# A change to a kernel

A Trainium2 kernel in raw Bass. Each change is traced through the code before it is run; then its result is given, and at the end why.

## The inputs

From the reference program:

~~~python
D_MODEL = 1024
BATCH = 1
SEQ = 2048
DEPTH = 1
MIX_WIDTH = D_MODEL
GLA_HEADS = 4
GLA_DV = (MIX_WIDTH // 2) // GLA_HEADS
GLA_DK = GLA_DV // 2
GLA_GATE_RANK = 16
GLA_GATE_NORM = 16.0
GLA_CHUNK = 16
RET_HEADS = 4
RET_DK = (MIX_WIDTH // 2) // RET_HEADS
RET_DV = RET_DK
RET_CHUNK = 128
ROPE_BASE = 10000.0
N_EXPERTS = 32
TOP_K = 4
D_EXPERT = D_MODEL
SWIGLU_LIMIT = 7.0
SWIGLU_ALPHA = 1.702
EPS = 1e-6
GLA_QK = GLA_HEADS * GLA_DK
GLA_VW = GLA_HEADS * GLA_DV
RET_QK = RET_HEADS * RET_DK
RET_VW = RET_HEADS * RET_DV
MIX_IN = 2 * GLA_QK + 2 * GLA_VW + GLA_GATE_RANK + 2 * RET_QK + 2 * RET_VW
kernel_name = 'hymba_gla_retnet_moe_adaln'
_drawn_inputs = setup_inputs
def setup_inputs(seed: int = 0) -> dict:
    key = jax.random.key(seed)
    ks = jax.random.split(key, 24)
    f32 = jnp.float32
    L, D, E, F = DEPTH, D_MODEL, N_EXPERTS, D_EXPERT
    nrm = lambda k, shape, fan: jax.random.normal(k, shape, f32) * (fan ** -0.5)
    x = jax.random.normal(ks[0], (BATCH, SEQ, D), f32)
    c = jax.random.normal(ks[1], (BATCH, D), f32)
    positions = (jnp.arange(SEQ, dtype=jnp.int32)[None, :]
                 + jax.random.randint(ks[2], (BATCH, 1), 0, 1024, dtype=jnp.int32))
    return {
        'x': x,
        'c': c,
        'positions': positions,
        'w_ada': nrm(ks[3], (L, D, 6 * D), D),
        'b_ada': 0.02 * jax.random.normal(ks[4], (L, 6 * D), f32),
        'norm1': 1.0 + 0.05 * jax.random.normal(ks[5], (L, D), f32),
        'w_in': nrm(ks[6], (L, D, MIX_IN), D),
        'w_gk2': nrm(ks[7], (L, GLA_GATE_RANK, GLA_QK), GLA_GATE_RANK),
        'b_gk': 0.1 * jax.random.normal(ks[8], (L, GLA_QK), f32),
        'gla_onorm': 1.0 + 0.05 * jax.random.normal(ks[9], (L, GLA_DV), f32),
        'ret_onorm': 1.0 + 0.05 * jax.random.normal(ks[10], (L, RET_DV), f32),
        'w_out': nrm(ks[11], (L, MIX_WIDTH, D), MIX_WIDTH),
        'norm2': 1.0 + 0.05 * jax.random.normal(ks[12], (L, D), f32),
        'w_router': nrm(ks[13], (L, D, E), D),
        'b_router': 0.01 * jax.random.normal(ks[14], (L, E), f32),
        'w_gu': nrm(ks[15], (L, E, D, 2 * F), D),
        'b_gu': 0.02 * jax.random.normal(ks[16], (L, E, 2 * F), f32),
        'w_down': nrm(ks[17], (L, E, F, D), F),
        'b_down': 0.02 * jax.random.normal(ks[18], (L, E, D), f32),
        'norm_f': 1.0 + 0.05 * jax.random.normal(ks[19], (D,), f32),
    }
def setup_inputs(seed=0):
    import zlib
    import numpy as np
    out = dict(_drawn_inputs(seed))
    spreads = {}
    factors = {'b_router': 2.673, 'b_gu': 6.905, 'b_down': 8.0}
    for name, (base, spread) in spreads.items():
        noise = np.random.default_rng([zlib.crc32(name.encode()), seed]).standard_normal(out[name].shape)
        drawn = base * np.exp(spread * noise) if base else spread * noise
        out[name] = __import__('jax').numpy.asarray(drawn.astype(out[name].dtype))
    for name, factor in factors.items():
        out[name] = (out[name] * factor).astype(out[name].dtype)
    return out
~~~

## The kernel

This version passes the check below. Parts that the changes do not touch are left out, as marked.

~~~python
from contextlib import ExitStack
import numpy as np
import concourse.bass as bass
from concourse import mybir
P = 128
F32 = mybir.dt.float32
F32R = mybir.dt.float32r
I32 = mybir.dt.int32
ALU = mybir.AluOpType
ACT = mybir.ActivationFunctionType
AX_X = mybir.AxisListType.X
D = 1024
S = 2048
NT = S // P
KD = D // P
N = 512
EPS = 1e-6
GH, GDK, GDV, RANK = 4, 64, 128, 16
RH, RDK = 4, 128
# ... lines 20 to 27 left out
E = 32
TOPK = 4
GT = 3
HALF, HR = GT, P // 2
# ... lines 32 to 36 left out
PIECES = 4
SK = KD // PIECES
RAW = 2 * PIECES
FIELDS = 7
LIMIT = 7.0
# ... lines 42 to 44 left out
class Kit:
    def __init__(self, nc, ctx, phase):
        self.nc, self.ctx, self.phase, self.signals = nc, ctx, phase, []
    def sb(self, name, shape, dt=F32):
        return self.ctx.enter_context(self.nc.sbuf_tensor(f"{self.phase}_{name}", shape, dt))
# ... lines 50 to 54 left out
    def sems(self, names):
        return [self.sem(n) for n in names.split()]
# ... lines 57 to 59 left out
class Steps:
    def __init__(self, eng, sem, per_turn=0):
        self.eng, self.sem, self.per_turn, self.base, self.n = eng, sem, per_turn, 0, 0
    def turn(self, i):
        self.base, self.n = i * self.per_turn, 0
    def __call__(self, ins, wait=True):
        ins.then_inc(self.sem, 1)
# ... lines 67 to 124 left out
    at, n = {}, 0
    for name, a in parts.items():
        at[name] = (n, a.shape[1])
# ... lines 128 to 131 left out
GAMMA_TILE = [float(np.exp(P * np.log(1.0 - 2.0 ** (-5.0 - h)))) for h in range(RH)]
def phase_modulation(nc, k, A, keep):
# ... lines 134 to 143 left out
    HALF = RDK // 2
# ... lines 145 to 147 left out
    acc = k.ps("acc", [P, 2, N])
    turned = k.ps("turned", [P, N])
    pos_in, pos_ready, pos_turned, angle_step, angle_ready, sin_done = k.sems(
# ... lines 151 to 156 left out
    c_in, b_in, const_in, exp_done, dve_step, row_ready, row_turned = k.sems(
        "c_in b_in const_in exp_done dve_step row_ready row_turned")
    silu_ready, acc_full, acc_read, scale_ready = k.sems("silu_ready acc_full acc_read scale_ready")
    zero_set, ssq_done, root_done = k.sems("zero_set ssq_done root_done")
# ... lines 161 to 165 left out
    with nc.Block() as block:
# ... lines 167 to 175 left out
        def _(act):
# ... lines 177 to 183 left out
            act.dma_start(b[:], row(A["b_ada"][:, 0:2 * D])).then_inc(b_in, 16)
# ... lines 185 to 189 left out
            nc.scalar.activation(rs[:], ssq[:], ACT.Sqrt, scale=1.0 / D, bias=keep["const"]("eps")).then_inc(root_done, 1)
# ... lines 191 to 196 left out
        def _(pool):
# ... lines 198 to 207 left out
            pool.dma_start(keep["h2"][S:ROWS, :].rearrange("r (a n) -> r a n", n=P),
                           zeros.to_broadcast([P, D // P, P])).then_inc(zero_out, 16)
# ... lines 210 to 213 left out
        def _(dve):
# ... lines 215 to 225 left out
            def evacuate(n):
# ... lines 227 to 231 left out
                nc.vector.tensor_tensor(out[:, cols], acc[:, n % 2], b[:, n * N:(n + 1) * N], ALU.add).then_inc(acc_read, 1)
# ... lines 233 to 274 left out
def phase_projection(nc, k, A, keep):
# ... lines 276 to 292 left out
    MODS, PIECES = 4, 2
# ... lines 294 to 297 left out
    piece_used, mod_full, mod_b_in, mod_ready, mod_out = k.sems("piece_used mod_full mod_b_in mod_ready mod_out")
    post_step, post_done = k.sems("post_step post_done")
# ... lines 300 to 302 left out
    acc = k.ps("acc", [P, 2, N])
    racc = k.ps("racc", [P, N])
    sq_done, dve_step, h_ready, t_done, hi_done, lo_done = k.sems(
        "sq_done dve_step h_ready t_done hi_done lo_done")
    whi_done, wlo_done, mm_done, acc_read, r_done, r_read, rank_in, rank_set, rhi_done, rlo_done = k.sems(
# ... lines 308 to 313 left out
    with nc.Block() as block:
# ... lines 315 to 362 left out
        def _(act):
# ... lines 364 to 373 left out
            def square(half, i):
# ... lines 375 to 379 left out
                nc.scalar.activation(rs[:, i % 2:i % 2 + 1], ssq[:, i % 2:i % 2 + 1], ACT.Sqrt, scale=1.0 / D,
                                     bias=keep["const"]("eps")).then_inc(sq_done, 1)
# ... lines 382 to 387 left out
            def evacuate(half, c, i):
                act.wait_ge(mm_done, (half * NC_IN + c) * HT + i + 2)
                act.wait_ge(out_done[i % 2], ((half * NC_IN + c) * (HT // 2) + i // 2 + 1) * 16)
                if c in (C_Q, C_K):
                    scale = keep["xi_zeta"][:, 0:RH] if c == C_Q else keep["xi_zeta"][:, RH:2 * RH]
                    for h in range(RH):
                        cols = slice(h * RDK, (h + 1) * RDK)
                        ins = nc.scalar.activation(stage[:, i % 2, cols], acc[:, i % 2, cols], ACT.Identity,
                                                   scale=scale[:, h:h + 1])
                    ins.then_inc(acc_read, 1)
# ... lines 398 to 429 left out
        def _(sp):
            with sp.Fori(0, 2) as half:
                for c in range(NC_IN):
# ... lines 433 to 439 left out
                    for b in range(2 if c == 0 else 0):
                        sp.wait_ge(r_read, half * 2 + b + 2)
                        sp.dma_start(keep["glr"][:, bass.ds((half * 2 + b) * N, N)], glr_stage[:]).then_inc(glr_out, 16)
# ... lines 443 to 446 left out
        def _(dve):
# ... lines 448 to 475 left out
            for half in range(2):
# ... lines 477 to 487 left out
                def mod_piece(m, s):
                    q = m * KD + s
                    dve.wait_ge(piece_in[s % PIECES], ((half * MODS + m) * (KD // PIECES) + s // PIECES + 1) * 16)
                    if s == 0:
                        ins = nc.vector.tensor_scalar(mod_sum[:], w_ada[:, 0], keep["silu"][:, 0:1], None, ALU.mult)
                    else:
                        dve.wait_ge(piece_used, half * MODS * KD + q)
                        ins = nc.vector.scalar_tensor_tensor(out=mod_sum[:], in0=w_ada[:, s % PIECES],
                                                             scalar=keep["silu"][:, s:s + 1], in1=mod_sum[:],
                                                             op0=ALU.mult, op1=ALU.add)
                    ins.then_inc(piece_used, 1)
# ... lines 499 to 589 left out
def phase_mixer(nc, k, A, keep):
# ... lines 591 to 604 left out
    w_out_in, g1_in, w_gated, w_hi_done, w_lo_done = k.sems("w_out_in g1_in w_gated w_hi_done w_lo_done")
# ... lines 606 to 617 left out
    R = k.sb("ret_state", [P, RH, RDK])
# ... lines 619 to 624 left out
    glr_in, glr_set, setup_dma, pool_set, wait_carrier = k.sems("glr_in glr_set setup_dma pool_set wait_carrier")
# ... lines 626 to 632 left out
        at, width = CONST_AT[name]
# ... lines 634 to 638 left out
    with nc.Block() as block:
        @block.sync
        def _(sp):
# ... lines 642 to 649 left out
            def load_early(t, u):
# ... lines 651 to 653 left out
                sp.dma_start(early[:, u, 0:N], proj_t[:, bass.ds(t, 1), 0:N]).then_inc(early_in[u], 16)
                sp.dma_start(early[:, u, N:3 * N], proj_t[:, bass.ds(t, 1), C_RQ:C_RQ + 2 * N]).then_inc(early_in[u], 16)
            def load_values(t, u):
# ... lines 657 to 659 left out
                sp.dma_start(late[:, u, GV:GV + N], proj_t[:, bass.ds(t, 1), C_GV:C_GV + N]).then_inc(values_in[u], 16)
                sp.dma_start(late[:, u, RK:RK + 2 * N], proj_t[:, bass.ds(t, 1), C_RK:C_RK + 2 * N]).then_inc(values_in[u], 16)
            def load_gates(t, u):
                sp.wait_ge(ev["out"], t + 1)
                sp.sem_inc(wait_carrier, 1)
                sp.dma_start(late[:, u, GG:GG + N], proj_t[:, bass.ds(t, 1), C_GG:C_GG + N]).then_inc(gates_in[u], 16)
                sp.dma_start(late[:, u, RG:RG + N], proj_t[:, bass.ds(t, 1), C_RG:C_RG + N]).then_inc(gates_in[u], 16)
            def store(t, u):
                sp.wait_ge(ev["out"], t + 3)
                sp.sem_inc(wait_carrier, 1)
                sp.dma_start(o_t[:, bass.ds(t + 1, 1)], o_out[:, u]).then_inc(o_done[u], 16)
# ... lines 671 to 696 left out
        def _(pool):
# ... lines 698 to 703 left out
            def low_rank(t):
                pool.wait_ge(ev["z"], t + 2)
                nc.gpsimd.tensor_copy(glr[:], glr_t[:, bass.ds(t * P, P)]).then_inc(ev["glr"], 1)
            def k_up(t, u, j):
                pool.wait_ge(early_in[u], (j + 1) * 32)
                pool.wait_ge(ev["exps"], t + 3)
                pool.wait_ge(ev["gu"], t + 1)
                nc.gpsimd.tensor_tensor(kup[:, u], early[:, u, C_GK:C_GK + GH * GDK], eb[:, u, 2 * P:4 * P],
                                        ALU.mult).then_inc(ev["kup"], 1)
            def gate_weights(u, j):
# ... lines 714 to 717 left out
                nc.gpsimd.tensor_tensor(at, at, g1[:, bass.ds(c, 1)], ALU.mult).then_inc(w_gated, 1)
# ... lines 719 to 732 left out
        def _(act):
            load_ln_exp(nc)
            def logs(t):
# ... lines 736 to 741 left out
                nc.scalar.activation(az_l[:], az_e[:], ACT.Ln, bias=const("ones")[:, 0:1]).then_inc(ev["ln"], 1)
# ... lines 743 to 762 left out
            def roots(t):
                act.wait_ge(ev["red"], t + 3)
                act.wait_ge(ev["sqg"], t + 3)
                nc.scalar.activation(lnv[:], var[:], ACT.Ln, scale=1.0 / GDV, bias=const("eps")).then_inc(ev["lnv"], 1)
# ... lines 767 to 769 left out
            def gla_out(t, u):
# ... lines 771 to 775 left out
                for h in range(GH):
                    ins = nc.scalar.activation(sq[:, h], oc[:, u, h], ACT.Square, accum_out=var[:, h:h + 1])
                ins.then_inc(ev["sqg"], 1)
# ... lines 779 to 810 left out
        def _(dve):
# ... lines 812 to 820 left out
            def differences(t):
# ... lines 822 to 828 left out
                for c in range(NSUB):
                    ref = c * SUB + SUB // 2 - 1
                    ins = nc.vector.tensor_tensor(dk[:, :, kfrom[c]:kfrom[c] + kcols[c]], bp[:, :, 0:kcols[c]],
                                                  bp[:, :, ref:ref + 1].to_broadcast([P, PAIR, kcols[c]]), ALU.subtract)
                ins.then_inc(ev["d"], 1)
# ... lines 834 to 853 left out
            def output(t, u, j):
# ... lines 855 to 857 left out
                for h in range(2 * GH):
                    gate = (GG if h < GH else RG - GH * GDV) + h * GDV
                    ins = nc.vector.scalar_tensor_tensor(out=o_out[:, u, h * GDV:(h + 1) * GDV], in0=oc[:, u, h],
                                                         scalar=r8[:, h:h + 1], in1=late[:, u, gate:gate + GDV],
                                                         op0=ALU.mult, op1=ALU.mult)
                ins.then_inc(ev["out"], 1)
            def step(i, u, j):
# ... lines 865 to 867 left out
                for c in range(NSUB):
                    cols = slice(c * SUB, (c + 1) * SUB)
                    ins = nc.vector.tensor_tensor(
                        sg[0:kcols[c], :, cols], heads(b_gs[:], GH)[0:kcols[c], :, cols],
                        const("causal_scaled")[0:kcols[c], cols].unsqueeze(1).to_broadcast([kcols[c], GH, SUB]), ALU.mult)
                ins.then_inc(ev["sg"], 1)
# ... lines 874 to 882 left out
                dve.wait_ge(ev["gu"], now)
                dve.wait_ge(ev["go"], now)
                for h in range(GH):
                    pr, rows = h // 2, slice((h % 2) * GDK, (h % 2 + 1) * GDK)
                    cols = slice((h % 2) * GDV, (h % 2 + 1) * GDV)
                    ins = nc.vector.scalar_tensor_tensor(
                        out=St[rows, pr, cols], in0=St[rows, pr, cols], scalar=eb[rows, u, (pr + 1) * P - 1:(pr + 1) * P],
                        in1=b_gu[rows, pr * 2 * GDV + cols.start:pr * 2 * GDV + cols.stop], op0=ALU.mult, op1=ALU.add)
                ins.then_inc(ev["gS"], 1)
                dve.wait_ge(ev["ru"], now)
                dve.wait_ge(ev["ro"], now)
                for h in range(RH):
                    ins = nc.vector.scalar_tensor_tensor(out=R[:, h], in0=R[:, h], scalar=GAMMA_TILE[h],
                                                         in1=b_ru[:, h * RDK:(h + 1) * RDK], op0=ALU.mult, op1=ALU.add)
                ins.then_inc(ev["rR"], 1)
# ... lines 898 to 918 left out
        def _(pe):
# ... lines 920 to 946 left out
            def step(i, u, j):
# ... lines 948 to 989 left out
                mm.then_inc(ev["gu"], 1)
# ... lines 991 to 1003 left out
def routing_programs(nc, k, A, keep):
# ... lines 1005 to 1036 left out
    acc, tp, tq = k.ps("acc", [P, 2, N]), k.ps("tp", [P, KD, P]), k.ps("tq", [P, KD, P])
    names = ("x2a rkr t1 ohi olo mma mm x2 sq lnv rs h2 t2 h2t lg lgs ex W mask rk wt wtc bd yi rec stored").split()
    ev = {n: k.sem("ev_" + n) for n in names}
    setup_dma, pool_set, dve_step, h2_out, place_out, empty_set, empty_out = k.sems(
# ... lines 1041 to 1043 left out
    first_in, first_hi, first_lo, bd_gated, bd_hi, bd_lo = k.sems("first_in first_hi first_lo bd_gated bd_hi bd_lo")
    wait_carrier, table_ready, table_t = k.sems("wait_carrier table_ready table_t")
# ... lines 1046 to 1053 left out
    def sync(sp):
        def load_o(i, u):
            sp.wait_ge(ev["t1"], i + 1)
            sp.dma_start(o[:, u], o_t[:, bass.ds(i + 1, 1)]).then_inc(o_in[u], 16)
        def load_x(i, u):
            sp.wait_ge(ev["x2"], i + 1)
            sp.dma_start(x[:, u], x_t[:, bass.ds(i, 1)]).then_inc(x_in[u], 16)
# ... lines 1061 to 1071 left out
        def store_y(t, u):
            sp.wait_ge(ev["yi"], t + 3)
            sp.sem_inc(wait_carrier, 1)
            for half in range(2):
                sp.dma_start(y_t[half][:, bass.ds(t, 1)], yi[:, u, half * N:(half + 1) * N]).then_inc(y_out[u], 16)
# ... lines 1077 to 1112 left out
    def scalar(act):
# ... lines 1114 to 1127 left out
        def step(i, u, j):
# ... lines 1129 to 1132 left out
            nc.scalar.activation(lnv[:], ssq[:], ACT.Ln, scale=1.0 / D, bias=const("eps")).then_inc(ev["lnv"], 1)
# ... lines 1134 to 1142 left out
            act.dma_start(h2_t[:, bass.ds(i, 1)], h2[:]).then_inc(h2_out, 16)
            act.wait_ge(ev["t2"], now)
            act.wait_ge(ev["lg"], last)
            for b in range(2):
                ins = nc.scalar.copy(h2T[:, 4 * b:4 * b + 4], tq[:, 4 * b:4 * b + 4])
            ins.then_inc(ev["h2t"], 1)
# ... lines 1149 to 1153 left out
            nc.scalar.activation(ex[:], lg[:], ACT.Exp, bias=neg[:]).then_inc(ev["ex"], 1)
# ... lines 1155 to 1162 left out
    def vector(dve):
# ... lines 1164 to 1167 left out
        SETUP, BEFORE, PER = own.n + 1, 15, 25
        def setup():
# ... lines 1170 to 1174 left out
            lo = slice(E, 2 * E)
            nc.vector.tensor_tensor(bd3[lo], bd[lo], bd3[lo], ALU.subtract).then_inc(bd_lo, 1)
# ... lines 1177 to 1185 left out
        def residual(t, u, j, c):
# ... lines 1187 to 1189 left out
            nc.vector.tensor_tensor(x2[:, u, cols], acc[:, c], x[:, u, cols], ALU.add).then_inc(ev["x2" if c else "x2a"], 1)
# ... lines 1191 to 1289 left out
        number, expert = const("number"), col[:, 1:2]
# ... lines 1291 to 1302 left out
        one = sel[:, 0:1]
# ... lines 1304 to 1324 left out
    def tensor(pe):
# ... lines 1326 to 1332 left out
        def product(t, u, c, s0=0, s1=KD):
# ... lines 1334 to 1336 left out
            for s in range(s0, s1):
                at = c * GH + s % GH
                mm = split_product(nc, acc[:, c], ohi[:, u, s], olo[:, u, s], w_hi[:, s // GH, at], w_lo[:, s // GH, at],
# ... lines 1340 to 1342 left out
        def step(i, u, j):
# ... lines 1344 to 1368 left out
            nc.tensor.matmul(sm[:, E:2 * E], const("before"), mask[:], start=True, stop=True)
# ... lines 1370 to 1397 left out
        nc.tensor.matmul(sm[:, E:2 * E], tT[:], const("before")[0:E, 0:E], start=True, stop=True)
        nc.tensor.matmul(sm[:, 2 * E:3 * E], hT[:], const("before")[0:E, 0:E], start=True, stop=True).then_inc(table_t, 1)
# ... lines 1400 to 1405 left out
def expert_programs(nc, k, A, keep):
    const = keep["const"]
    NCH, NGU = 6, 4
    raw = pieces_of(keep["raw"])
    whi, wlo = ([keep["first"][:, part], keep["split"][:, part]] for part in range(2))
    ahi, alo = k.sb("a_hi", [P, SLOTS, KD, P], F32R), k.sb("a_lo", [P, GT, KD, P], F32R)
    bias = k.sb("bias", [P, 2 * D])
    g2 = k.sb("g2", [P, D])
    xs = k.sb("rows", [P, SLOTS, D])
    xhi, xlo = (keep["split"][:, part].rearrange("p s n -> p (s n)").rearrange("p (t s n) -> p t s n", t=SLOTS, s=KD)
# ... lines 1416 to 1422 stand in the diff
    word = k.sb("word", [1, NG + 1], I32)
    acc = k.ps("acc", [P, 5, N])
    tx = k.ps("tx", [P, 2, 4, P])
# ... lines 1426 to 1435 stand in the diff
    raw_in = [k.sem(f"raw_in{s}") for s in range(RAW)]
    gu_b = A["b_gu"].rearrange("o e n -> (o e) n")
# ... lines 1438 to 1444 stand in the diff
    def column(c):
        return (c % 2) * D + (c // 2) * N
    EXPERT, TILES, BEFORE, PLACE, COUNT, TOTAL, HALVES = range(FIELDS)
    WORD = 1 << 23
    def field(eng, g, f, most):
        return eng.value_load(table[0:1, bass.ds(g * FIELDS + f, 1)], min_val=0, max_val=most)
    def load_word(eng, g):
        return eng.value_load(word[0:1, bass.ds(g, 1)], min_val=0, max_val=WORD - 1)
    def full_tiles(w, shift=0):
        return (w >> shift) & (HALF_BIT - 1)
    def half_tiles(w, shift=0):
        return (w >> (shift + 2)) & 1
    def place_in(w, after=0):
        return ((w >> 14) + after).with_bounds(min_val=0, max_val=PLACES - 1)
    class Group:
        def __init__(self, eng, g):
            self.word = load_word(eng, g)
            self.T, self.H = full_tiles(self.word), half_tiles(self.word)
            self.nT, self.nH = full_tiles(self.word, 3), half_tiles(self.word, 3)
            self.U, self.nU = self.T + self.H, self.nT + self.nH
            self.before = (self.word >> 6) & 255
            self.g = g
        def has(self, t):
            return self.H > 0 if t == HALF else self.T > t
        def chunk_tile(self, c, t):
            if t == HALF:
                return self.before * NCH + self.U * (c + 1) + 1
            return self.before * NCH + self.U * c + (t + 2)
        def chunks_before(self, c):
            return self.before * NCH + self.U * c + 1
        def pair_tile(self, q, t):
            if t == HALF:
                return self.before * 2 + self.U * (q + 1) + 1
            return self.before * 2 + self.U * q + (t + 2)
        def turn(self, t):
            return self.before + self.H + t if t else self.before
        def landed(self, tiles):
            return (self.before + tiles) * 16 + 16
        def pieces(self, n):
            return self.g * (PIECES * NCH) + (n + RAW)
    def sync(sp):
        sp.wait_ge(rows_left, LEFT)
        sp.sem_inc(hi_done, PIECES)
        sp.sem_inc(lo_done, RAW + PIECES)
        sp.sem_inc(read_done, 1)
        sp.wait_ge(rows_in, 16)
        sp.dma_start(g2[:], keep["mods"][:, 3]).then_inc(g2_in, 16)
        sp.wait_ge(word_set, 1)
# ... lines 1493 to 1498 stand in the diff
                expert = field(sp, g, EXPERT, E - 1)
# ... lines 1500 to 1512 stand in the diff
    def gpsimd(pool):
        for s in (ta_done, alo_done, act_done):
            pool.sem_inc(s, 1)
        pool.sem_inc(tx_done, 1)
        def fetch_tile(t, rows=P):
            pool.indirect_dma_start(out=xs[0:rows, t], out_offset=None, in_=keep["h2"],
                                    in_offset=bass.IndirectOffsetOnAxis(ap=next_token[0:rows, t:t + 1], axis=0)
                                    ).then_inc(rows_in, 16)
        pool.wait_ge(rec_in, 16)
        nc.gpsimd.tensor_copy(next_token[:, 0:GT], rec[:, 0:GT, 0]).then_inc(next_set, 1)
        pool.wait_ge(next_set, 1)
        pool.sem_inc(wait_carrier, 1)
        fetch_tile(0)
        nc.gpsimd.memset(rec[:, PLACES:], S).then_inc(pad_set, 1)
        pool.wait_ge(pad_set, 1)
        nc.gpsimd.memset(xs[HR:P, HALF], 0.0).then_inc(pad_set, 1)
        nc.gpsimd.memset(act_row[HR:P, HALF], 0.0).then_inc(pad_set, 1)
        pool.wait_ge(rows_in, 16)
        pool.wait_ge(word_set, 1)
        first = full_tiles(load_word(pool, 0))
        for t in range(1, GT):
            with pool.If(first > t):
                fetch_tile(t)
        for half in range(2):
            pool.dma_start(keep["y"][half][S:S + 1, 0:NG + 1].bitcast(I32), word[:]).then_inc(y_out[half], 16)
# ... lines 1538 to 1543 stand in the diff
                next_word = load_word(pool, g + 1)
                with pool.If(G.nT > 0):
                    pool.wait_ge(tx_done, G.before + G.U + 1)
                    pool.sem_inc(wait_carrier, 1)
                    place = place_in(next_word)
                    nc.gpsimd.tensor_copy(next_token[:, 0:GT], rec[:, bass.ds(place, GT), 0]).then_inc(next_set, 1)
                    place = place_in(next_word, G.nT)
                    nc.gpsimd.tensor_copy(next_token[:, HALF:SLOTS], rec[:, bass.ds(place, 1), 0]).then_inc(next_set, 1)
                    pool.wait_ge(next_set, g * 2 + 3)
                    pool.sem_inc(wait_carrier, 1)
                    for t in range(GT):
                        with pool.If(G.nT > t):
                            fetch_tile(t)
                    with pool.If(G.nH > 0):
                        fetch_tile(HALF, HR)
                for half in range(2):
                    pool.wait_ge(y_out[half], G.landed(0))
                    pool.sem_inc(wait_carrier, 1)
                place = place_in(G.word)
                nc.gpsimd.tensor_copy(token[:, 0:GT], rec[:, bass.ds(place, GT), 0]).then_inc(token_set, 1)
                nc.gpsimd.tensor_copy(share[:, 0:GT], rec[:].bitcast(F32)[:, bass.ds(place, GT), 1]).then_inc(share_set, 1)
                place = place_in(G.word, G.T)
                nc.gpsimd.tensor_copy(token[:, HALF:SLOTS], rec[:, bass.ds(place, 1), 0]).then_inc(token_set, 1)
# ... lines 1567 to 1572 stand in the diff
                            rows = HR if t == HALF else P
                            pool.wait_ge(read_done, G.chunk_tile(c, t))
                            pool.sem_inc(wait_carrier, 1)
                            pool.indirect_dma_start(
                                out=keep["y"][c - NGU],
                                out_offset=bass.IndirectOffsetOnAxis(ap=token[0:rows, t:t + 1], axis=0),
                                in_=weighted_at(c, t), in_offset=None, compute_op=ALU.add).then_inc(y_out[c - NGU], 16)
        for half in range(2):
            pool.wait_ge(y_out[half], total * 16 + 16)
    def scalar(act):
# ... lines 1583 to 1594 left out
        def rows_hi(turn, t):
            act.wait_ge(tx_done, turn + 2)
            n = HR if t == HALF else P
            for b in range(2):
                nc.scalar.copy(xhi[:, t, 4 * b:4 * b + 4, 0:n], tx[:, b, :, 0:n]).then_inc(xhi_done, 1)
        nc.scalar.activation(act_row[:, 0, 0:1], const("eps"), ACT.Silu).then_inc(sg_set, 1)
        act.wait_ge(sg_set, 1)
        act.wait_ge(rows_in, 16)
        act.dma_start(rec[:, GT:PLACES], listed[:, GT:PLACES]).then_inc(rest_in, 16)
        rows_hi(0, 0)
        act.wait_ge(word_set, 1)
        count = field(act, 0, COUNT, NG)
        with act.Fori(0, NG) as g:
            with act.If(count > g):
                G = Group(act, g)
                nT = G.nT
                def activations_hi(q, t):
                    act.wait_ge(ta_done, G.pair_tile(q, t))
                    n = HR if t == HALF else P
# ... lines 1614 to 1620 stand in the diff
                        rows_hi(G.turn(t), t)
                for n in range(PIECES, 2 * PIECES + PIECES // 2):
                    if n % 2 == 0 and n // 2 - 1 < GT:
                        own_rows_hi(n // 2 - 1)
                    weights_hi(g, n, G.chunks_before(n // PIECES - 1))
                for t in range(SLOTS):
                    with act.If(G.has(t)):
                        if t < 2:
                            act.wait_ge(y_out[t], G.landed(0))
# ... lines 1630 to 1632 left out
                for t in range(SLOTS):
                    with act.If(G.has(t)):
# ... lines 1635 to 1637 left out
                for t in range(SLOTS):
                    with act.If(G.has(t)):
# ... lines 1640 to 1643 left out
                with act.If(nT > 0):
                    rows_hi(G.before + G.U, 0)
                for n in range(5 * PIECES + PIECES // 2, 6 * PIECES):
                    weights_hi(g, n, G.chunks_before(NGU))
                for t in range(1, SLOTS):
                    with act.If(G.has(t)):
                        activations_hi(1, t)
                with act.If(G.nH > 0):
                    rows_hi(G.before + G.U + 1, HALF)
                for half in range(2):
                    with act.If(nT > 0):
                        for n in range(half * PIECES // 2, (half + 1) * PIECES // 2):
                            weights_hi(g + 1, n, G.chunks_before(NGU + 1))
                act.nop()
    def vector(dve):
        dve.wait_ge(rows_left, LEFT)
        dve.wait_ge(keep["table_t"], 3)
        own = Steps(dve, word_step)
# ... lines 1662 to 1664 left out
        one, made = fields[:, 0:NG + 1], word[:].unsqueeze(2)
# ... lines 1666 to 1677 left out
                                    ALU.subtract).then_inc(lo_done, 1)
        def rows_lo(turn, t):
            n = HR if t == HALF else P
            for b in range(2):
                dve.wait_ge(xhi_done, turn * 2 + (b + 1))
                at = slice(4 * b, 4 * b + 4)
                out = xhi[:, t, at, HR:P] if t == HALF else xlo[:, t, at]
                nc.vector.tensor_tensor(out, tx[:, b, :, 0:n], xhi[:, t, at, 0:n], ALU.subtract).then_inc(xlo_done, 1)
        def join(G, c):
# ... lines 1687 to 1695 stand in the diff
            c = 2 * q
            if t == HALF:
                if q == 0:
                    dve.wait_ge(y_out[1], G.landed(0))
                    dve.wait_ge(act_done, G.before * 2 + 1)
# ... lines 1701 to 1710 stand in the diff
                dve.wait_ge(act_done, G.before * 2 + 1)
            elif t < 2:
                dve.wait_ge(act_done, G.before * 2 + G.U + 1)
            else:
                dve.wait_ge(sg_done, G.pair_tile(q, t - 2) - 1)
            dve.wait_ge(mm_done, G.chunk_tile(c, t))
            nc.vector.tensor_tensor(gu[:, t % 2], acc[:, bank(c, t)], bias[:, column(c):column(c) + N],
                                    ALU.add).then_inc(read_done, 1)
        def up_times_gate(G, q, t):
            c, u = 2 * q + 1, t % 2
# ... lines 1721 to 1734 stand in the diff
                dve.wait_ge(sg_done, G.before * 2 + G.U * (q + 1))
            else:
                dve.wait_ge(act_done, G.pair_tile(q, t - 2))
            nc.vector.scalar_tensor_tensor(out=gu[:, u], in0=acc[:, bank(c, t)], scalar=1.0,
                                           in1=bias[:, column(c):column(c) + N], op0=ALU.add,
                                           op1=ALU.add).then_inc(read_done, 1)
            dve.wait_ge(read_done, G.chunk_tile(c, t))
            nc.vector.tensor_scalar(gu[:, u], gu[:, u], LIMIT + 1.0, 1.0 - LIMIT, ALU.min, ALU.max).then_inc(clip_step, 1)
            dve.wait_ge(clip_step, G.pair_tile(q, t) - 1)
            nc.vector.scalar_tensor_tensor(out=act_row[:, t], in0=act_row[:, t], scalar=float(MOST_GATE),
                                           in1=gu[:, u], op0=ALU.min, op1=ALU.mult).then_inc(act_done, 1)
# ... lines 1746 to 1752 left out
        count = field(dve, 0, COUNT, NG)
        with dve.Fori(0, NG) as g:
            with dve.If(count > g):
                G = Group(dve, g)
                G.halves = field(dve, g, HALVES, E)
                nT = G.nT
                def activations_lo(q, t):
                    s = slice(4 * q, 4 * q + 4)
                    dve.wait_ge(ahi_done, G.pair_tile(q, t) - 1)
                    out, n = (ahi[:, t, s, HR:P], HR) if t == HALF else (alo[:, t, s], P)
                    nc.vector.tensor_tensor(out, ta[:, :, 0:n], ahi[:, t, s, 0:n], ALU.subtract).then_inc(alo_done, 1)
                def weigh(c, t):
# ... lines 1765 to 1773 stand in the diff
                    if c == NGU and t == 0:
                        dve.wait_ge(share_set, G.g * 2 + 2)
                    if c == NGU + 1 and t == 0:
                        dve.wait_ge(y_out[1], G.landed(0))
                    if c == NGU + 1 and t == 1:
                        dve.wait_ge(y_out[0], G.landed(G.U))
                    nc.vector.scalar_tensor_tensor(
                        out=weighted_at(c, t), in0=acc[:, bank(c, t)],
                        scalar=share[:, t:t + 1],
                        in1=g2[:, cols], op0=ALU.mult, op1=ALU.mult).then_inc(read_done, 1)
                def own_rows_lo(t):
                    with dve.If(G.T > t):
                        rows_lo(G.turn(t), t)
                for c in range(NGU):
# ... lines 1788 to 1791 left out
                    for t in range(SLOTS):
                        with dve.If(G.has(t)):
# ... lines 1794 to 1802 left out
                with dve.If(nT > 0):
                    rows_lo(G.before + G.U, 0)
                for n in range(5 * PIECES + PIECES // 2, 6 * PIECES):
                    weights_lo(g, n)
                weigh(NGU, 0)
                for t in range(1, SLOTS):
                    with dve.If(G.has(t)):
                        activations_lo(1, t)
                        weigh(NGU, t)
                with dve.If(G.nH > 0):
                    rows_lo(G.before + G.U + 1, HALF)
                with dve.If(nT > 0):
                    for n in range(PIECES):
                        weights_lo(g + 1, n)
                for t in range(SLOTS):
                    with dve.If(G.has(t)):
                        weigh(NGU + 1, t)
                dve.nop()
    def tensor(pe):
# ... lines 1822 to 1826 left out
        def activations(G, q, t):
            pe.wait_ge(act_done, G.pair_tile(q, t))
            pe.wait_ge(alo_done, G.pair_tile(q, t) - 1)
            for s in range(4):
                mm = nc.tensor.transpose(ta[:, s], act_row[:, t, s * P:(s + 1) * P], ident)
# ... lines 1832 to 1834 left out
        pe.wait_ge(rows_in, 16)
# ... lines 1836 to 1838 left out
        pe.wait_ge(pad_set, 3)
        count = field(pe, 0, COUNT, NG)
        with pe.Fori(0, NG) as g:
            with pe.If(count > g):
                G = Group(pe, g)
                nT = G.nT
                def next_row():
                    with pe.If(nT > 0):
                        pe.wait_ge(rows_in, (G.before + G.U + G.nU) * 16)
                        pe.wait_ge(xlo_done, (G.before + G.U) * 2 + 2)
                        rows(0)
                def next_half():
                    with pe.If(G.nH > 0):
                        pe.wait_ge(xlo_done, (G.before + G.U) * 2 + 4)
                        rows(HALF)
                def own_rows(t):
                    with pe.If(G.T > t):
                        pe.wait_ge(rows_in, (G.before + G.U) * 16)
                        pe.wait_ge(xlo_done, G.turn(t) * 2 + 2)
                        rows(t)
                for c in range(NCH):
                    pe.wait_ge(lo_done, G.pieces(PIECES * c + 1))
                    for t in range(SLOTS):
                        with pe.If(G.has(t)):
                            if c == 0:
                                pe.wait_ge(xlo_done, G.before * 2 + 6 if t == HALF else G.turn(t) * 2 + 4)
                            if t > 0:
                                pe.wait_ge(read_done, G.chunk_tile(c - 1, t) if c else G.chunks_before(0))
                            elif c >= 2:
                                pe.wait_ge(read_done, G.chunk_tile(c - 2, 0))
                            a_hi, a_lo = (xhi, xlo) if c < NGU else (ahi, alo)
                            for s in range(KD):
# ... lines 1871 to 1880 left out
                                if c == NGU and t == 0:
                                    if s == 0:
                                        pe.wait_ge(alo_done, G.before * 2 + G.U + 1)
# ... lines 1884 to 1901 left out
                pe.wait_ge(read_done, G.chunk_tile(NGU, 0))
                pe.nop()
    return sync, gpsimd, scalar, vector, tensor
def phase_tokens(nc, k, A, keep):
    keep["rows_left"], keep["table_step"] = k.sems("rows_left table_step")
# ... lines 1907 to 1910 left out
    expert = expert_programs(nc, k, A, keep)
# ... lines 1912 to 1932 left out
def phase_finish(nc, k, A, keep):
# ... lines 1934 to 1939 left out
    nf_in, sq_done, rms_done, inv_done, done = k.sems("nf_in sq_done rms_done inv_done done")
# ... lines 1941 to 1944 left out
    with nc.Block() as block:
        @block.sync
        def _(sp):
            sp.dma_start(nf[:], A["norm_f"].partition_broadcast(P)).then_inc(nf_in, 16)
# ... lines 1949 to 1954 left out
        def _(act):
            for i in range(NT):
# ... lines 1957 to 1959 left out
                nc.scalar.activation(rms[:, i:i + 1], ssq[:, i:i + 1], ACT.Sqrt, scale=1.0 / D,
                                     bias=const("eps")).then_inc(rms_done, 1)
# ... lines 1962 to 2024 left out
def kernel(**inputs):
# ... lines 2026 to 2030 left out
    A = {n: nc.dram_tensor("in_" + n, a.shape, mybir.dt.from_np(a.dtype), kind="ExternalInput").ap()
# ... lines 2032 to 2036 left out
~~~

## The check

Each version is built for the chip and then run in the instruction-level simulator with its race detector on. The run must end, and the outputs must be finite and agree with the reference within bounds. A version can fail by a data race, a semaphore race, a deadlock, NaN or inf, wrong values, a read of memory that it has not written, or a refusal by the build. The simulator fills memory that was never written with NaN and refuses most reads of bytes that still belong to an earlier tile.

## Change 1, to the kernel above

~~~diff
--- before.py
+++ after.py
@@ -1416,7 +1416,9 @@
                 for part in (2, 3))
     gu = k.sb("gate_up", [P, 2, N])
     act_row = k.sb("act_row", [P, SLOTS, N])
-    half_lo, half_gu = k.sb("half_lo", [HR, N]), k.sb("half_gate_up", [HR, N])
+    half_tiles_own = k.sb("half_lo_gate_up", [P, 2, N])
+    half_lo, half_gu = half_tiles_own[0:HR, 0], half_tiles_own[0:HR, 1]
+    bias_rows = [half_tiles_own[p:p + 1].rearrange("p a n -> p (a n)") for p in (HR, HR + 32)]
     rec = k.sb("rec", [P, PLACES + GT, 2], I32)
     next_token, token, share = k.sb("next_token", [P, SLOTS], I32), k.sb("token", [P, SLOTS], I32), k.sb("share", [P, SLOTS])
     table = k.sb("table", [1, FIELDS * (NG + 2)], I32)
@@ -1426,10 +1428,10 @@
     ta = k.ps("ta", [P, 4, P])
     (word_set, rec_in, g2_in, g2_set, bias_in, hi_done, lo_done, mm_done, read_done, sg_done, act_done,
      ta_done, ahi_done, alo_done, tx_done, xhi_done, xlo_done, rows_in, y_out0, y_out1, clip_step, wait_carrier,
-     sg_set, word_step, next_set, token_set, share_set, rest_in, pad_set, half_step) = k.sems(
+     sg_set, word_step, next_set, token_set, share_set, rest_in, pad_set, half_step, bias_set) = k.sems(
          "word_set rec_in g2_in g2_set bias_in hi_done lo_done mm_done read_done sg_done act_done "
          "ta_done ahi_done alo_done tx_done xhi_done xlo_done rows_in y_out0 y_out1 clip_step wait_carrier "
-         "sg_set word_step next_set token_set share_set rest_in pad_set half_step")
+         "sg_set word_step next_set token_set share_set rest_in pad_set half_step bias_set")
     rows_left, LEFT = keep["rows_left"], 5
     y_out = [y_out0, y_out1]
     mm_piece = [k.sem(f"mm_piece{j}") for j in range(PIECES - 1)] + [mm_done]
@@ -1438,7 +1440,7 @@
     MOST_GATE = SIG * LIMIT / (1.0 + np.exp(-SIG * LIMIT))
     def weighted_at(c, t):
         if t == HALF:
-            return half_gu[:] if c == NGU + 1 else act_row[0:HR, HALF]
+            return half_gu if c == NGU + 1 else act_row[0:HR, HALF]
         return gu[:, 1] if c == NGU + 1 and t == 0 else act_row[:, t]
     def bank(c, t):
         return c % 2 if t == 0 else t + 1
@@ -1493,6 +1495,10 @@
         sp.wait_ge(rows_in, full_tiles(load_word(sp, 0)) * 16)
         sp.sem_inc(wait_carrier, 1)
         count = field(sp, 0, COUNT, NG)
+        def load_bias_rows(of):
+            for j in range(2):
+                sp.dma_start(bias_rows[j], gu_b[bass.ds(of, 1), j * D:(j + 1) * D]).then_inc(bias_in, 16)
+        load_bias_rows(field(sp, 0, EXPERT, E - 1))
         with sp.Fori(0, NG) as g:
             with sp.If(count > g):
                 G = Group(sp, g)
@@ -1500,13 +1506,13 @@
                 def load(n, of):
                     sp.wait_ge(lo_done, G.pieces(n - RAW + 1))
                     sp.dma_start(raw[:, n % RAW], expert_piece(A, of, n % (PIECES * NCH))).then_inc(raw_in[n % RAW], 16)
-                sp.wait_ge(act_done, G.before * 2 + 1)
-                sp.dma_start(bias[:], gu_b[bass.ds(expert, 1), :].rearrange("o n -> (o n)").partition_broadcast(P)
-                             ).then_inc(bias_in, 16)
                 for n in range(RAW, PIECES * NCH):
                     load(n, expert)
                 next_expert = field(sp, g + 1, EXPERT, E - 1)
                 with sp.If(G.nT > 0):
+                    sp.wait_ge(bias_set, g * 2 + 2)
+                    sp.sem_inc(wait_carrier, 1)
+                    load_bias_rows(next_expert)
                     for n in range(PIECES * NCH, PIECES * NCH + RAW):
                         load(n, next_expert)
                 sp.nop()
@@ -1538,6 +1544,17 @@
         pool.wait_ge(rest_in, 16)
         pool.wait_ge(pad_set, 3)
         count, total = field(pool, 0, COUNT, NG), field(pool, 0, TOTAL, NG * SLOTS)
+        def spread_bias(turn):
+            pool.wait_ge(bias_in, turn * 32 + 32)
+            pool.sem_inc(wait_carrier, 1)
+            for j in range(2):
+                nc.gpsimd.partition_broadcast(bias[:, j * D:(j + 1) * D], bias_rows[j], P).then_inc(bias_set, 1)
+                pool.wait_ge(bias_set, turn * 2 + j + 1)
+                pool.sem_inc(wait_carrier, 1)
+        first_full = full_tiles(load_word(pool, 0))
+        pool.wait_ge(rows_in, first_full * 16)
+        pool.sem_inc(wait_carrier, 1)
+        spread_bias(0)
         with pool.Fori(0, NG) as g:
             with pool.If(count > g):
                 G = Group(pool, g)
@@ -1567,6 +1584,14 @@
                 nc.gpsimd.tensor_copy(share[:, HALF:SLOTS], rec[:].bitcast(F32)[:, bass.ds(place, 1), 1]).then_inc(share_set, 1)
                 pool.wait_ge(token_set, g * 2 + 2)
                 pool.sem_inc(wait_carrier, 1)
+                with pool.If(G.nT > 0):
+                    pool.wait_ge(act_done, (G.before + G.U) * 2 + 1)
+                    pool.sem_inc(wait_carrier, 1)
+                    pool.wait_ge(share_set, g * 2 + 2)
+                    pool.sem_inc(wait_carrier, 1)
+                    pool.wait_ge(rows_in, (G.before + G.U + G.nU) * 16)
+                    pool.sem_inc(wait_carrier, 1)
+                    spread_bias(g + 1)
                 for c in (NGU, NGU + 1):
                     for t in range(SLOTS):
                         with pool.If(G.has(t)):
@@ -1614,7 +1639,7 @@
                     nc.scalar.copy(ahi[:, t, 4 * q:4 * q + 4, 0:n], ta[:, :, 0:n]).then_inc(ahi_done, 1)
                 def gate(q, t):
                     act.wait_ge(read_done, G.chunk_tile(2 * q, t))
-                    out, gate_in = (act_row[0:HR, t], half_gu[:]) if t == HALF else (act_row[:, t], gu[:, t % 2])
+                    out, gate_in = (act_row[0:HR, t], half_gu) if t == HALF else (act_row[:, t], gu[:, t % 2])
                     nc.scalar.activation(out, gate_in, ACT.Silu, scale=SIG).then_inc(sg_done, 1)
                 def own_rows_hi(t):
                     with act.If(G.T > t):
@@ -1687,9 +1712,9 @@
             dve.wait_ge(mm_done, G.chunk_tile(c, HALF))
             lo = acc[HR:P, bank(c, HALF)]
             if c < NGU:
-                ins = nc.vector.tensor_tensor(half_lo[:], lo, bias[HR:P, column(c):column(c) + N], ALU.add)
+                ins = nc.vector.tensor_tensor(half_lo, lo, bias[HR:P, column(c):column(c) + N], ALU.add)
             else:
-                ins = nc.vector.tensor_copy(half_lo[:], lo)
+                ins = nc.vector.tensor_copy(half_lo, lo)
             ins.then_inc(half_step, 1)
             dve.wait_ge(half_step, G.halves * 8 + (c + 1 if c < NGU else 2 * c - 3))
         def gate_bias(G, g, q, t):
@@ -1701,10 +1726,10 @@
                 else:
                     dve.wait_ge(act_done, G.pair_tile(0, HALF))
                 join(G, c)
-                nc.vector.tensor_tensor(half_gu[:], acc[0:HR, bank(c, t)], half_lo[:], ALU.add).then_inc(read_done, 1)
+                nc.vector.tensor_tensor(half_gu, acc[0:HR, bank(c, t)], half_lo, ALU.add).then_inc(read_done, 1)
                 return
             if q == 0 and t == 0:
-                dve.wait_ge(bias_in, (g + 1) * 16)
+                dve.wait_ge(bias_set, g * 2 + 2)
             if q == 0 and t == 1:
                 dve.wait_ge(y_out[1], G.landed(0))
             if q == 0 and t < 2:
@@ -1721,14 +1746,14 @@
             if t == HALF:
                 dve.wait_ge(sg_done, G.pair_tile(q, t) - 1)
                 join(G, c)
-                nc.vector.scalar_tensor_tensor(out=half_gu[:], in0=acc[0:HR, bank(c, t)], scalar=1.0, in1=half_lo[:],
+                nc.vector.scalar_tensor_tensor(out=half_gu, in0=acc[0:HR, bank(c, t)], scalar=1.0, in1=half_lo,
                                                op0=ALU.add, op1=ALU.add).then_inc(read_done, 1)
                 dve.wait_ge(read_done, G.chunk_tile(c, t))
-                nc.vector.tensor_scalar(half_gu[:], half_gu[:], LIMIT + 1.0, 1.0 - LIMIT, ALU.min, ALU.max
+                nc.vector.tensor_scalar(half_gu, half_gu, LIMIT + 1.0, 1.0 - LIMIT, ALU.min, ALU.max
                                         ).then_inc(clip_step, 1)
                 dve.wait_ge(clip_step, G.pair_tile(q, t) - 1)
                 nc.vector.scalar_tensor_tensor(out=act_row[0:HR, t], in0=act_row[0:HR, t], scalar=float(MOST_GATE),
-                                               in1=half_gu[:], op0=ALU.min, op1=ALU.mult).then_inc(act_done, 1)
+                                               in1=half_gu, op0=ALU.min, op1=ALU.mult).then_inc(act_done, 1)
                 return
             dve.wait_ge(mm_done, G.chunk_tile(c, t))
             if t < 2:
@@ -1765,9 +1790,9 @@
                     cols = slice((c - NGU) * N, (c - NGU + 1) * N)
                     if t == HALF:
                         join(G, c)
-                        nc.vector.tensor_tensor(half_lo[:], acc[0:HR, bank(c, t)], half_lo[:], ALU.add).then_inc(half_step, 1)
+                        nc.vector.tensor_tensor(half_lo, acc[0:HR, bank(c, t)], half_lo, ALU.add).then_inc(half_step, 1)
                         dve.wait_ge(half_step, G.halves * 8 + 2 * (c - 1))
-                        nc.vector.scalar_tensor_tensor(out=weighted_at(c, t), in0=half_lo[:], scalar=share[0:HR, t:t + 1],
+                        nc.vector.scalar_tensor_tensor(out=weighted_at(c, t), in0=half_lo, scalar=share[0:HR, t:t + 1],
                                                        in1=g2[0:HR, cols], op0=ALU.mult, op1=ALU.mult).then_inc(read_done, 1)
                         return
                     dve.wait_ge(mm_done, G.chunk_tile(c, t))
~~~

### Trace

1. Hunks in order.
 - `half_lo`/`half_gu` become APs on partitions 0..63 of `half_tiles_own` [P,2,N]; `bias_rows` are partitions 64 and 96 of it.
 - A new semaphore `bias_set`.
 - `weighted_at` drops `[:]`.
 - SP prologue: `load_bias_rows` for group 0, two DMAs on `bias_in`.
 - SP loop: the `act_done` wait and the broadcast DMA into `bias` go; the next group's rows are loaded behind `bias_set`.
 - Pool: `spread_bias`, called once before the loop and once per group with a successor.
 - ACT `gate`, DVE `join`, `gate_bias`, `up_times_gate`, `weigh`: renamed operands; the DVE wait on `bias_in` becomes one on `bias_set`.

2. Space and shapes. The old pair was two [64,512] fp32 tensors, 2 KiB per partition each. A tensor of fewer partitions still reserves its bytes on all 128, so 4 KiB becomes 4 KiB. `half_tiles_own[0:HR, 0]` is [64,512], as before. `bias_rows[j]` is [1,1024] after `"p a n -> p (a n)"`, and the source `gu_b[bass.ds(of,1), j*D:(j+1)*D]` is [1,1024]. Two halves cover 2·D = 2048, the width of `bias`. Shapes match.

3. Do the rows overlap the half tile's data? Every printed write to `half_lo`/`half_gu` covers partitions 0..63. Rows sit on 64 and 96. The bytes are disjoint, and both starts are quadrant starts. Inputs of DVE instructions keep their start partition: `half_lo` at 0, `acc[0:HR]` at 0; in `join`, `lo` and `bias[HR:P]` both start at 64, unchanged.

4. First trip of the counts. SP has passed `rows_left`, `word_set` and `rows_in`, then issues two DMAs: `bias_in` goes to 32. Pool waits `bias_in >= turn*32+32` = 32. The semaphore is shared by two DMAs, and the Trainium skill's DMA page warns that partial increments of two in-flight DMAs can mix. Here the wait asks for the full sum of both, with no third DMA issued yet, so 32 implies both landed. Broadcast j=0 gives `bias_set` 1, waited; j=1 gives 2, waited. DVE waits `g*2+2` = 2.

5. Middle trip, g=1 with a successor. SP waits `bias_set >= 4`. Spread(1), run inside g=0, set 3 and 4, so rows of group 1 have been read before rows of group 2 overwrite them. Then `bias_in` reaches 96; spread(2) waits 2·32+32 = 96. A DMA for turn 2 cannot be issued before spread(1) ended, so nothing of turn 2 can feed the wait for 64. One pair outstanding at a time; the count is clean.

6. WAR on `bias`. Spread(g+1) overwrites `bias` after `act_done >= (before+U)*2+1`. `act_done` starts at 1 (pool `sem_inc`) and rises twice per tile (q = 0, 1), so that value is reached only when all activations of group g are done. Bias is read by `gate_bias`, `up_times_gate` and `join` for c < NGU only, and each read feeds the tile's `act_done` instruction through `read_done`/`sg_done` or `half_step` waits. With before=0, U=3: wait 7 = 1+6. No bias read of group g remains.

7. RAW on `bias`. DVE waits only at `q == 0 and t == 0`. Tile 0 comes first in the slots loop, and the removed `bias_in` wait stood on the same line, so later tiles and `join` on DVE follow it. The two broadcasts both have to increment for 2g+2; the first alone gives 2g+1.

8. Could the removed SP `act_done` wait have guarded anything else? It stood directly before the `bias` DMA, and so also ahead of the `raw` loads. `raw` loads have their own `lo_done` waits, from which `load(n)` needs n−7 pieces finished. The guard on `bias` now stands on the pool.

9. Does the pool's longer stall form a cycle? Spread(g+1) precedes the scatters of group g. It needs `act_done` of g, `share_set`, `rows_in` and SP's rows.
 - `act_done` of g needs `y_out` only at `G.landed(0)`, earlier groups' scatters, already issued.
 - `rows_in >= (before+U+nU)*16` counts gathers the pool issued earlier, the last nU of them in the same trip, nT plus the half when nH > 0: before=0, U=3, nU=4 gives 112. It is the full sum issued.
 - SP's rows come after `load(23)`, which waits `G.pieces(16)`, pieces 0..15 split. The printed DVE lines put pieces from 22 on after the chunk loop, and pieces below 22 are likely split before those; the exact lines are left out. No `y_out` of group g stands before the first `weigh(NGU+1, ...)`.
 - DVE blocks on `y_out[0] >= G.landed(G.U)` only in `weigh(NGU+1, 1)`, after those pieces. SP issues the rows before `load(24..31)`, which do need later pieces.
 Thus SP, then pool, then scatters, then DVE: no cycle.

10. `share_set` for `weigh(NGU,0)` is incremented before the spread, so DVE does not wait through it. On the last group nT = 0: SP loads no rows and pool does no spread; `bias_in` and `bias_set` have no dangling wait. The gate is `G.nT > 0` on both engines from the same word.

11. Prologue: does the pool touch `bias` while an earlier phase owns the bytes? Its write follows `bias_in`, which follows SP's `rows_left`. The first pool wait, `first_full*16`, is the same value SP waits for: tile 0 plus tiles 1..T−1 when T is 3 gives 48, all issued.

12. Is the new pool operand legal? `partition_broadcast` is SBUF to SBUF, fp32, one source partition, 128 outputs; no PSUM operand. The source lies in another core's partitions than most outputs, and GPSIMD has links between cores. The Trainium skill's GPSIMD page warns that consecutive Pool instructions are no barrier between cores; here the source comes from a DMA waited for, and every consumer waits on `bias_set`. The skill does not say whether a start partition of 64 or 96 is accepted by this instruction, which stays the open point. In-flight pool gathers and `y_out` of earlier groups are drained before in-loop spreads; before spread(0) only the `word` write into `keep["y"]` may be outstanding, and it shares no bytes.

13. Weighing. No race, miscount or cycle follows from the printed lines. The riskiest access is the pool's overwrite of `bias` for g+1 during group g, closed by `pool.wait_ge(act_done, (G.before + G.U) * 2 + 1)`. Residual risk: a build refusal of the broadcast from partitions 64 and 96. The forecast is a pass.

Verdict before the run: it passes the check (chance of passing: 71 in 100).

### Result

The version passed the check. It also gave the right result on a Trainium2 chip.

## Why change 1 passed

A near version failed with a data race:

~~~text
RaceCondition: Serialization hazard (Pool instruction with Q7 core 4 reading SBUF partitions 64-79 then Pool instruction with Q7 core 0 reading SBUF partitions 64-79): the earlier instruction completes at semaphore $167 >= 80 and engine Pool has only waited for $167 >= 48 when the current instruction issues; two Q7 cores both reading, or both writing, the same 16 SBUF partitions at the same time can corrupt data and hang the Pool engine (seen on trn2 hardware). Make the Pool engine wait for the earlier instruction's completion before it issues the current one.
Earlier instruction:
[cut]
~~~

From that version to this one:

~~~diff
--- before.py
+++ after.py
@@ -1552,4 +1552,7 @@
                 pool.wait_ge(bias_set, turn * 2 + j + 1)
                 pool.sem_inc(wait_carrier, 1)
+        first_full = full_tiles(load_word(pool, 0))
+        pool.wait_ge(rows_in, first_full * 16)
+        pool.sem_inc(wait_carrier, 1)
         spread_bias(0)
         with pool.Fori(0, NG) as g:
@@ -1586,4 +1589,6 @@
                     pool.sem_inc(wait_carrier, 1)
                     pool.wait_ge(share_set, g * 2 + 2)
+                    pool.sem_inc(wait_carrier, 1)
+                    pool.wait_ge(rows_in, (G.before + G.U + G.nU) * 16)
                     pool.sem_inc(wait_carrier, 1)
                     spread_bias(g + 1)
~~~

The riskiest place is the new Pool broadcast from `bias_rows`, which start at partitions 64 and 96, beside Pool's own gathers. In a Pool compute instruction the Q7 cores are counted from the operand's start partition, so the broadcast from 64 has core 0 reading 64-79. A full `fetch_tile` reads `next_token[0:rows, t:t + 1]`, where core 4 reads 64-79.

The rule comes from the message: two Q7 cores must not read the same 16 partitions at once, so Pool must wait for the earlier instruction's completion.

The near version lacked both `rows_in` waits. Its message names Pool as having waited for 48 while the earlier instruction completes at 80. The semaphore is likely `rows_in`: 48 is three first tiles, 80 the fifth gather, issued inside the loop. Before `spread_bias(0)` at most 48 can be due, so the pair is likely a next-group gather and `spread_bias(g + 1)`. `pool.wait_ge(rows_in, (G.before + G.U + G.nU) * 16)` closes it. For U=3, nU=2 that is 80.

The 48 likely reached Pool through `bias_in`, because SP waits for the first tiles before loading the rows. The wait before `spread_bias(0)` states that same value; a version with only one of the two waits is not run.

The trace in hindsight. Steps 9 and 11 recounted the `rows_in` waits correctly, and step 12 said the gathers "are drained before in-loop spreads". The trace, however, used those waits for deadlock and buffer ownership; it never saw that two cores reading the same partitions is itself a hazard, nor that cores count from the operand's start. So the deciding line was checked but its reason was missed.

Step 9 partly rested on left-out split lines. Its order of SP, pool, scatters, DVE is borne out by a run that ended. Step 12's open doubt, whether a broadcast from partitions 64 and 96 is accepted, is settled by the build and by the correct result on the chip.

To carry over. When a Pool compute instruction gets an operand that starts above partition 0, count its Q7 cores from that start and check that Pool has waited for every earlier Pool instruction, gathers included, in which a different core accesses the same 16 partitions in the same direction: both reading, or both writing.
